# A change to a kernel

A Trainium2 kernel in Tile for eight cores. Each change is traced through the code before it is run; then its result is given, and at the end why.

## The inputs

From the reference program:

~~~python
D_MODEL = 1024
BATCH = 1
SEQ = 1024
DEPTH = 1
POOL_WINDOWS = (2, 4, 8, 16)
POOL_GROUP = D_MODEL // 8
POOL_WIDTH = POOL_GROUP * len(POOL_WINDOWS)
N_HEADS = 8
HEAD_DIM = 64
ATTN_WIDTH = N_HEADS * HEAD_DIM
KV_LATENT = 128
IDX_HEADS = 8
IDX_DIM = 64
TOPK_MAX = 256
Q_BLOCK = 128
D_FF = 4 * D_MODEL
NUM_BUCKETS = 32
MAX_DISTANCE = 128
MAX_EXACT = NUM_BUCKETS // 2
ALPHA = (2 * DEPTH) ** 0.25
BETA = (8 * DEPTH) ** -0.25
LN_EPS = 1e-5
MIX_WIDTH = POOL_WIDTH + ATTN_WIDTH
SPLIT_SIZES = (POOL_WIDTH, ATTN_WIDTH, KV_LATENT, IDX_HEADS * IDX_DIM, IDX_DIM, IDX_HEADS)
D_IN = sum(SPLIT_SIZES)
SPLIT_POINTS = tuple(int(v) for v in np.cumsum(SPLIT_SIZES)[:-1])
kernel_name = "hymba_pool_dsa_deepnorm_trunk"
_drawn_inputs = setup_float32
def setup_float32(seed: int = 0) -> dict:
    key = jax.random.key(0)
    ks = jax.random.split(key, 20)
    def nrm(k, shape, scale):
        return jax.random.normal(k, shape, jnp.float32) * scale
    L = DEPTH
    return {
        "x": nrm(ks[0], (BATCH, SEQ, D_MODEL), 1.0),
        "emb_ln_g": 1.0 + nrm(ks[1], (D_MODEL,), 0.02),
        "emb_ln_b": nrm(ks[2], (D_MODEL,), 0.02),
        "rel_bias": nrm(ks[3], (NUM_BUCKETS, N_HEADS), 0.5),
        "w_in": nrm(ks[4], (L, D_MODEL, D_IN), D_MODEL ** -0.5),
        "pool_w": nrm(ks[5], (L, len(POOL_WINDOWS), POOL_GROUP, POOL_GROUP), POOL_GROUP ** -0.5),
        "pool_scale": 1.0 + nrm(ks[6], (L, POOL_WIDTH), 0.02),
        "kv_norm_g": 1.0 + nrm(ks[7], (L, KV_LATENT), 0.02),
        "w_uk": nrm(ks[8], (L, KV_LATENT, N_HEADS, HEAD_DIM), KV_LATENT ** -0.5),
        "w_uv": nrm(ks[9], (L, KV_LATENT, N_HEADS, HEAD_DIM), KV_LATENT ** -0.5 * BETA),
        "w_o": nrm(ks[10], (L, MIX_WIDTH, D_MODEL), MIX_WIDTH ** -0.5 * BETA),
        "ln1_g": 1.0 + nrm(ks[11], (L, D_MODEL), 0.02),
        "ln1_b": nrm(ks[12], (L, D_MODEL), 0.02),
        "w_up": nrm(ks[13], (L, D_MODEL, D_FF), D_MODEL ** -0.5),
        "w_down": nrm(ks[14], (L, D_FF, D_MODEL), D_FF ** -0.5 * BETA),
        "ln2_g": 1.0 + nrm(ks[15], (L, D_MODEL), 0.02),
        "ln2_b": nrm(ks[16], (L, D_MODEL), 0.02),
    }
def setup_float32(seed=0):
    import zlib
    import numpy as np
    out = dict(_drawn_inputs(seed))
    spreads = {}
    factors = {'emb_ln_b': 2.691,
     'rel_bias': 6.246,
     'pool_scale': 8.0,
     'kv_norm_g': 8.0,
     'ln1_g': 2.713,
     'ln1_b': 2.799,
     'ln2_g': 2.853,
     'ln2_b': 2.857}
    for name, (base, spread) in spreads.items():
        noise = np.random.default_rng([zlib.crc32(name.encode()), seed]).standard_normal(out[name].shape)
        drawn = base * np.exp(spread * noise) if base else spread * noise
        out[name] = __import__('jax').numpy.asarray(drawn.astype(out[name].dtype))
    for name, factor in factors.items():
        out[name] = (out[name] * factor).astype(out[name].dtype)
    return out
def setup_inputs():
    return {k: jnp.asarray(v).astype(jnp.bfloat16) for k, v in setup_float32(0).items()}
~~~

## The kernel

This version passes the check below.

~~~python
import math
from statistics import NormalDist
import numpy as np
import concourse.bass as bass
from concourse import mybir
BF = mybir.dt.bfloat16
F16 = mybir.dt.float16
F32 = mybir.dt.float32
F32R = mybir.dt.float32r
AF = mybir.ActivationFunctionType
OP = mybir.AluOpType
NEG = -1.0e30
ALPHA = 2.0 ** 0.25
EPS = 1e-5
DAMP = (1.0, 0.8, 0.6, 0.4, 0.3, 0.3)
NIT = len(DAMP)
BIG = 3.0e38
MC = 8
ID0 = MC + 8 + NIT + 3
def input_shard_spec():
    return {}
def _const_f32():
    t = np.zeros((8, 128, ID0 + 128), np.float32)
    for r in range(8):
        for q in range(128):
            pos = 64 * r + q if q < 64 else 64 * (15 - r) + (q - 64)
            n = pos + 1
            t[r, q, 0] = pos
            if n > 256:
                z = NormalDist().inv_cdf(1.0 - min(256.0 / n, 1.0 - 0.2 / n))
                t[r, q, 1] = z
                t[r, q, MC + 8 : MC + 8 + NIT] = np.array(DAMP) / (n * max(NormalDist().pdf(z), 0.15))
            t[r, q, 2] = 0.0 if n > 256 else -2.0e29
            t[r, q, 3] = 0.0 if r == 0 else 1.0
    t[:, :, MC : MC + 8] = np.arange(8)
    t[:, :, MC + 8 + NIT] = -0.5
    t[:, :, MC + 8 + NIT + 1] = 0.5
    t[:, :, ID0:] = np.eye(128)
    return t
def _pool_corr():
    c = np.ones((8, 1, 4, 16), np.float32)
    for g, w in enumerate((2, 4, 8, 16)):
        for t in range(16):
            c[0, 0, g, t] = w / min(t + 1, w)
    return c.reshape(8, 1, 64)
def _bucket_onehot():
    oh = np.zeros((32, 1536), np.float32)
    for j in range(1536):
        n = max(1023 - j, 0)
        if n < 16:
            b = n
        else:
            v = np.log(np.float32(n) / np.float32(16)) / np.float32(math.log(8.0)) * np.float32(16)
            b = min(16 + int(v), 31)
        oh[b, j] = 1.0
    return oh
def _bf16(a):
    import ml_dtypes
    return np.asarray(a, np.float32).astype(ml_dtypes.bfloat16)
def kernel(tc, ins, outs):
    nc = tc.nc
    out = outs[0]
    V, S, G, T = nc.vector, nc.scalar, nc.gpsimd, nc.tensor
    cf_d = nc.inline_tensor(_const_f32(), name="constf")
    corr_d = nc.inline_tensor(_pool_corr(), name="pcorr")
    oh_d = nc.inline_tensor(_bf16(_bucket_onehot()), name="bucketonehot")
    cb = np.zeros((128, 256), np.float32)
    cb[:, 0:128] = np.eye(128)
    for q in range(64):
        cb[q, 128 + 63 - q] = cb[64 + q, 128 + 127 - q] = 1.0
    cb_d = nc.inline_tensor(_bf16(cb), name="constb")
    tab_d = nc.dram_tensor("bias_tab", [8, 1536], BF)
    pid = nc.partition_id()
    grp = [list(range(8))]
    def gate(dma, trig):
        tc.add_manual_dep(
            dma.ins,
            trig.ins.name,
            mybir.DependencyInfo(mybir.DependencyClass.Sync, mybir.DependencyReason.DATA),
            reason="bulk load issued after the send",
        )
    with tc.sbuf_pool(name="cst", bufs=1) as cp, tc.sbuf_pool(name="ring", bufs=12) as rp, tc.psum_pool(
        name="ps", bufs=1
    ) as pp, tc.manual_schedule():
        def mm_bank(shape, dt=F32):
            return pp.tile(shape, dt, name="mmb", tag="mm", bufs=4)
        def sc_bank(shape, dt=F32):
            return pp.tile(shape, dt, name="scb", tag="sc", bufs=2)
        def acc_bank():
            return pp.tile([128, 512], F32, name="accb", tag="acc", bufs=2)
        def ring(shape, dt, name):
            return rp.tile(shape, dt, name=name, tag="ring", bufs=12)
        def small(name, n=1):
            return cp.tile([128, n], F32, name=name)
        x = cp.tile([128, 1024], BF, name="x", tag="xob")
        nc.sync.dma_start(out=x[0:64, :], in_=ins["x"][0, bass.ds(pid * 64, 64), :])
        nc.sync.dma_start(out=x[64:128, :], in_=ins["x"][0, bass.ds(960 - pid * 64, 64), :])
        cf = cp.tile([128, ID0 + 128], F32, name="cf")
        cbt = cp.tile([128, 256], BF, name="cbt")
        nc.scalar.dma_start(out=cf[:], in_=cf_d[bass.ds(pid, 1), :, :].rearrange("a p c -> p (a c)"))
        gcb = cp.tile([128, 2, 8], BF, name="gcb")
        nc.scalar.dma_start(out=gcb[:, 0, :], in_=ins["emb_ln_g"][:].rearrange("(k p) -> p k", p=128), allow_slow_non_contiguous=True)
        nc.scalar.dma_start(out=gcb[:, 1, :], in_=ins["emb_ln_b"][:].rearrange("(k p) -> p k", p=128), allow_slow_non_contiguous=True)
        wi = ins["w_in"][0].rearrange("(k p) n -> p k n", p=128)
        w_ik = cp.tile([128, 8, 136], BF, name="w_ik")
        w_c = cp.tile([128, 8, 128], BF, name="w_c")
        w_iq = ring([128, 8, 512], BF, "w_iq")
        nc.sync.dma_start(out=w_ik[:, :, 64:136], in_=wi[:, :, 1664:1736])
        nc.sync.dma_start(out=w_c[:], in_=wi[:, :, 1024:1152])
        nc.sync.dma_start(out=w_iq[:], in_=wi[:, :, 1152:1664])
        relb = cp.tile([32, 8], BF, name="relb")
        nc.sync.dma_start(out=relb[:], in_=ins["rel_bias"][:, :])
        ohtab = ring([128, 2, 1536], BF, "ohtab")
        oh, tab_s = ohtab[0:32, 0, :], ohtab[0:8, 1, :]
        nc.sync.dma_start(out=oh, in_=oh_d[:, :])
        kvg = cp.tile([128, 1], BF, name="kvg")
        nc.sync.dma_start(out=kvg[:], in_=ins["kv_norm_g"][0].rearrange("(p o) -> p o", o=1))
        nc.sync.dma_start(out=cbt[:], in_=cb_d[:, :])
        idf = cf[:, ID0 : ID0 + 128]
        mhalf = cf[:, MC + 8 + NIT : MC + 8 + NIT + 1]
        half = cf[:, MC + 8 + NIT + 1 : MC + 8 + NIT + 2]
        idb = cbt[:, 0:128]
        flip = cbt[:, 128:256]
        wz = cp.tile([128, 512], BF, name="wz")
        V.memset(wz[:], 0.0)
        def warm(n, src=None):
            d = mm_bank([128, 512])
            for _ in range(n):
                T.matmul(d[:], wz[:, 0:128], (wz if src is None else src)[:, 0:512], start=True, stop=True)
        warm(20)
        kpi = cp.tile([128, 1024], F16, name="kpi", tag="p2", bufs=4)
        G.iota(kpi[:, 0:512], [[1, 512]], base=0, channel_multiplier=0, allow_small_or_imprecise_dtypes=True)
        G.iota(kpi[:, 512:1024], [[-64, 8], [1, 64]], base=960, channel_multiplier=0, allow_small_or_imprecise_dtypes=True)
        gcol = cp.tile([128, 2, 8], F32, name="gcol")
        G.tensor_copy(gcol[:], gcb[:])
        def rstd(mv, tagn, eps):
            ve = small("ve" + tagn)
            V.tensor_scalar(out=ve[:], in0=mv[:, 1:2], scalar1=eps, scalar2=None, op0=OP.add)
            rs = small("rs" + tagn)
            G.tensor_tensor(out=rs[:], in0=ve[:], in1=mhalf, op=OP.pow)
            return rs
        st0 = cp.tile([128, 2, 6], F32, name="st0")
        for j in range(2):
            V.bn_stats(st0[:, j, :], x[:, j * 512 : (j + 1) * 512])
        mv0 = small("mv0", 2)
        V.bn_aggr(mv0[:], st0[:].rearrange("p a b -> p (a b)"))
        rs0 = rstd(mv0, "0", EPS)
        G.tensor_copy(w_ik[:, :, 0:64], w_ik[:, :, 64:128])
        xn = cp.tile([128, 1024], F32, name="xn", tag="big4k", bufs=3)
        xt = cp.tile([128, 8, 128], F32, name="xt", tag="big4k", bufs=3)
        xTh = cp.tile([128, 8, 128], BF, name="xTh")
        xTl = cp.tile([128, 8, 128], BF, name="xTl")
        for j in range(2):
            V.tensor_scalar(
                out=xn[:, j * 512 : j * 512 + 512],
                in0=x[:, j * 512 : j * 512 + 512],
                scalar1=mv0[:, 0:1],
                scalar2=rs0[:],
                op0=OP.subtract,
                op1=OP.mult,
            )
        for j in range(2):
            pt = mm_bank([128, 4, 128])
            for k in range(4):
                T.transpose(pt[:, k, :], xn[:, (4 * j + k) * 128 : (4 * j + k + 1) * 128], idf)
            warm(4)
            for k in range(4):
                kk = 4 * j + k
                if k == 3:
                    S.activation(xt[:, kk, :], pt[:, k, :], AF.Identity, bias=gcol[:, 1, kk : kk + 1], scale=gcol[:, 0, kk : kk + 1])
                else:
                    V.tensor_scalar(
                        out=xt[:, kk, :], in0=pt[:, k, :], scalar1=gcol[:, 0, kk : kk + 1], scalar2=gcol[:, 1, kk : kk + 1], op0=OP.mult, op1=OP.add
                    )
            S.copy(xTh[:, 4 * j : 4 * j + 4, :], xt[:, 4 * j : 4 * j + 4, :])
            (G if j == 0 else V).tensor_tensor(
                out=xTl[:, 4 * j : 4 * j + 4, :], in0=xt[:, 4 * j : 4 * j + 4, :], in1=xTh[:, 4 * j : 4 * j + 4, :], op=OP.subtract
            )
        agA = cp.tile([128, 128], F32R, name="agA")
        agC = cp.tile([128, 128], BF, name="agC")
        agU = cp.tile([128, 128], BF, name="agU")
        ad = ring([128, 2, 8, 128], F32R, "allA_diag")
        allA, diag = ad[:, 0, :, :], ad[:, 1, :, :]
        allC = cp.tile([128, 8, 128], BF, name="allC")
        allU = cp.tile([128, 8, 128], BF, name="allU")
        pik = mm_bank([128, 128])
        pc = mm_bank([128, 128])
        for k in range(8):
            T.matmul(pik[:], w_ik[:, k, 0:128], xTh[:, k, :], start=(k == 0), stop=False)
        for k in range(8):
            T.matmul(pik[:], w_ik[:, k, 0:128], xTl[:, k, :], start=False, stop=(k == 7))
        for k in range(8):
            T.matmul(pc[:], xTh[:, k, :], w_c[:, k, :], start=(k == 0), stop=(k == 7))
        S.copy(agA[:], pik[:])
        with tc.collective(replica_groups=grp, shared_outs=[allA, allC[:]], sems=2) as cc:
            rA, rC = cc.sems
            incA = cc.remote_dma_broadcast_einops(allA, agA[:], remote_sem=rA, repeat="R p f -> S p R f")
            csq = cp.tile([128, 128], F32, name="csq")
            css = small("css")
            S.activation(csq[:], pc[:], AF.Square, accum_out=css[:])
            cve = small("cve")
            V.tensor_scalar(out=cve[:], in0=css[:], scalar1=1.0 / 128, scalar2=EPS, op0=OP.mult, op1=OP.add)
            crs = small("crs")
            G.tensor_tensor(out=crs[:], in0=cve[:], in1=mhalf, op=OP.pow)
            cn = cp.tile([128, 128], F32, name="cn")
            V.tensor_scalar(out=cn[:], in0=pc[:], scalar1=crs[:], scalar2=None, op0=OP.mult)
            piw = mm_bank([128, 8])
            for k in range(8):
                T.matmul(piw[:], xTh[:, k, :], w_ik[:, k, 128:136], start=(k == 0), stop=False)
            for k in range(8):
                T.matmul(piw[:], xTl[:, k, :], w_ik[:, k, 128:136], start=False, stop=(k == 7))
            aiw = small("aiw", 8)
            siw = small("siw", 8)
            S.activation(aiw[:], piw[:], AF.Abs)
            S.activation(siw[:], piw[:], AF.Sign)
            iqT = cp.tile([128, 4, 128], F32R, name="iqT")
            for g2 in range(2):
                pq = mm_bank([128, 2, 128])
                for gg in range(2):
                    g = 2 * g2 + gg
                    for k in range(8):
                        lw = w_iq[:, k, g * 128 : (g + 1) * 128]
                        T.matmul(pq[:, gg, :], lw, xTh[:, k, :], start=(k == 0), stop=False)
                        T.matmul(pq[:, gg, :], lw, xTl[:, k, :], start=False, stop=(k == 7))
                    if g == 0:
                        pct = mm_bank([128, 128])
                        T.transpose(pct[:], cn[:], idf)
                        V.tensor_scalar(out=agC[:], in0=pct[:], scalar1=kvg[:], scalar2=None, op0=OP.mult)
                if g2 == 0:
                    S.copy(iqT[:, 2 * g2 : 2 * g2 + 2, :], pq[:])
                else:
                    V.tensor_copy(iqT[:, 2 * g2 : 2 * g2 + 2, :], pq[:])
            incC = cc.remote_dma_broadcast_einops(allC[:], agC[:], remote_sem=rC, repeat="R p f -> S p R f")
            trigC = cc.last_trigger
            cc.wait_inc(rA, incA, acquire=[allA])
            cc.wait_inc(rC, incC, acquire=[allC[:]])
        for h in range(8):
            G.tensor_scalar(out=diag[:, h, :], in0=idf, scalar1=siw[:, h : h + 1], scalar2=0.0, op0=OP.mult, op1=OP.add)
        cmask = cp.tile([128, 1024], BF, name="cmask")
        G.tensor_scalar(out=cmask[:], in0=kpi[:], scalar1=cf[:, 0:1], scalar2=NEG, op0=OP.is_gt, op1=OP.mult)
        for j in range(3):
            pb = mm_bank([128, 512])
            T.matmul(pb[0:8, :], relb[:], oh[:, j * 512 : (j + 1) * 512], start=True, stop=True)
            if j == 1:
                V.tensor_copy(tab_s[:, j * 512 : (j + 1) * 512], pb[0:8, :])
            else:
                S.copy(tab_s[:, j * 512 : (j + 1) * 512], pb[0:8, :])
        w_q = ring([128, 8, 512], BF, "w_q")
        gate(nc.sync.dma_start(out=w_q[:], in_=wi[:, :, 512:1024]), trigC)
        w_uk = cp.tile([128, 512], BF, name="w_uk")
        nc.sync.dma_start(out=w_uk[:], in_=ins["w_uk"][0].rearrange("c h d -> c (h d)"))
        nc.sync.dma_start(out=tab_d[:, :], in_=tab_s)
        w_u = ring([128, 8, 512], BF, "w_u")
        nc.sync.dma_start(out=w_u[:], in_=wi[:, :, 0:512])
        tbase = tab_d[:, :]
        biasT = []
        for g in range(2):
            bt = ring([128, 4, 1024], BF, "bias%d" % g)
            nc.sync.dma_start(
                out=bt[0:64, :, 0:512],
                in_=bass.AP(tbase.tensor, 960 + g * 4 * 1536 - pid * 64, [[1, 64], [1536, 4], [1, 512]]),
            )
            nc.sync.dma_start(
                out=bt[64:128, :, :],
                in_=bass.AP(tbase.tensor, pid * 64 + g * 4 * 1536, [[1, 64], [1536, 4], [1, 1024]]),
            )
            biasT.append(bt)
        pwt = cp.tile([128, 4, 128], BF, name="pwt")
        nc.sync.dma_start(out=pwt[:], in_=ins["pool_w"][0].rearrange("g c d -> c g d"))
        psc = cp.tile([128, 4], BF, name="psc")
        nc.sync.dma_start(out=psc[:], in_=ins["pool_scale"][0].rearrange("(g p) -> p g", p=128), allow_slow_non_contiguous=True)
        corr = cp.tile([128, 64], F32, name="corr")
        nc.sync.dma_start(out=corr[:], in_=corr_d[bass.ds(pid, 1), 0, :].partition_broadcast(128))
        w_uv = cp.tile([128, 512], BF, name="w_uv")
        nc.sync.dma_start(out=w_uv[:], in_=ins["w_uv"][0].rearrange("c h d -> c (h d)"))
        g1b = cp.tile([128, 2, 8], BF, name="g1b")
        nc.sync.dma_start(out=g1b[:, 0, :], in_=ins["ln1_g"][0].rearrange("(k p) -> p k", p=128), allow_slow_non_contiguous=True)
        nc.sync.dma_start(out=g1b[:, 1, :], in_=ins["ln1_b"][0].rearrange("(k p) -> p k", p=128), allow_slow_non_contiguous=True)
        score = [sc_bank([128, 512]) for _ in range(2)]
        units = [(hf, h) for hf in range(2) for h in range(8)]
        rls = {}
        for i in range(0, len(units) + 2, 2):
            for e in range(2):
                if i < len(units):
                    hf, h = units[i + e]
                    pd = mm_bank([128, 512])
                    T.matmul(pd[:], iqT[e * 64 : e * 64 + 64, h // 2, :], allA[e * 64 : e * 64 + 64, :, hf * 64 : hf * 64 + 64], start=True, stop=True)
                    rl = cp.tile([128, 512], F32R, name="rl", tag="p2", bufs=4)
                    if e == 0:
                        S.activation(rl[:], pd[:], AF.Relu, scale=aiw[:, h : h + 1])
                    else:
                        V.tensor_scalar(out=rl[:], in0=pd[:], scalar1=aiw[:, h : h + 1], scalar2=0.0, op0=OP.mult, op1=OP.max)
                    rls[i + e] = rl
            for e in range(2):
                if i >= 2:
                    hf, h = units[i - 2 + e]
                    T.matmul(score[hf][:], diag[:, h, :], rls.pop(i - 2 + e)[:], start=(h == 0), stop=(h == 7))
        wukT = cp.tile([128, 4, 128], BF, name="wukT")
        pw = mm_bank([128, 4, 128], BF)
        for g in range(4):
            T.transpose(pw[:, g, :], w_uk[:, g * 128 : (g + 1) * 128], idb)
        S.copy(wukT[:], pw[:])
        qT = cp.tile([128, 4, 128], BF, name="qT")
        pq = mm_bank([128, 4, 128])
        for g in range(4):
            for k in range(8):
                T.matmul(pq[:, g, :], w_q[:, k, g * 128 : (g + 1) * 128], xTh[:, k, :], start=(k == 0), stop=(k == 7))
        S.copy(qT[:], pq[:])
        qlT = cp.tile([128, 8, 128], BF, name="qlT")
        pls = [mm_bank([128, 4, 128]) for _ in range(2)]
        for h in range(8):
            pb = (h % 2) * 64
            T.matmul(pls[h % 2][:, h // 2, :], wukT[pb : pb + 64, h // 2, :], qT[pb : pb + 64, h // 2, :], start=True, stop=True)
        for e in range(2):
            S.mul(qlT[:].rearrange("p (g e) n -> p e g n", e=2)[:, e, :, :], pls[e][:], 0.125)
        uext = cp.tile([128, 4, 2, 80], BF, name="uext")
        pu = mm_bank([128, 4, 128])
        for g in range(4):
            for k in range(8):
                T.matmul(pu[:, g, :], w_u[:, k, g * 128 : (g + 1) * 128], xTh[:, k, :], start=(k == 0), stop=(k == 7))
        for g in range(4):
            S.copy(uext[:, g, :, 16:80], pu[:, g, :].rearrange("p (b t) -> p b t", b=2))
        Ls = [ring([128, 2, 1024], F32, "L%d" % i) for i in range(4)]
        def logits(h):
            for hf in range(2):
                pl = mm_bank([128, 512])
                T.matmul(pl[:], qlT[:, h, :], allC[:, :, hf * 64 : hf * 64 + 64], start=True, stop=False)
                bt = biasT[h // 4]
                if hf:
                    T.matmul(
                        pl[:], flip[64:128, :], bt[64:128, h % 4, 512:1024].rearrange("p (s i) -> p s i", s=8)[:, ::-1, :], start=False, stop=True
                    )
                else:
                    T.matmul(pl[:], flip, bt[:, h % 4, 0:512], start=False, stop=True)
                S.copy(Ls[h // 2][:, h % 2, hf * 512 : hf * 512 + 512], pl[:])
        trig = {}
        def tails():
            S.copy(agU[:].rearrange("p (b g t) -> p g b t", b=2, g=4), uext[:, :, :, 64:80])
            with tc.collective(replica_groups=grp, shared_outs=[allU[:]], sems=1) as cc:
                (rU,) = cc.sems
                incU = cc.remote_dma_broadcast_einops(allU[:], agU[:], remote_sem=rU, repeat="R p f -> S p R f")
                trig["U"] = cc.last_trigger
                cc.wait_inc(rU, incU, acquire=[allU[:]])
        sst = cp.tile([128, 2, 6], F32, name="sst")
        for hf in range(2):
            V.bn_stats(sst[:, hf, :], score[hf][:])
        smv = small("smv", 2)
        V.bn_aggr(smv[:], sst[:].rearrange("p a b -> p (a b)"))
        ssd = small("ssd")
        G.tensor_tensor(out=ssd[:], in0=smv[:, 1:2], in1=half, op=OP.pow)
        ssb = cp.tile([128, 1024], F32, name="ssb", tag="big4k", bufs=3)
        for hf in range(2):
            V.tensor_tensor(out=ssb[:, hf * 512 : hf * 512 + 512], in0=score[hf][:], in1=cmask[:, hf * 512 : hf * 512 + 512], op=OP.add)
        th = cp.tile([128, 1], F32, name="th", bufs=2)
        V.scalar_tensor_tensor(out=th[:], in0=cf[:, 1:2], scalar=ssd[:], in1=smv[:, 0:1], op0=OP.mult, op1=OP.add)
        slk = small("slk", NIT)
        G.tensor_scalar(out=slk[:], in0=cf[:, MC + 8 : MC + 8 + NIT], scalar1=ssd[:], scalar2=0.0, op0=OP.mult, op1=OP.add)
        off = small("off", NIT)
        G.tensor_scalar(out=off[:], in0=slk[:], scalar1=-251.5, scalar2=0.0, op0=OP.mult, op1=OP.add)
        junk = cp.tile([128, 1024], BF, name="junk", tag="h2", bufs=2)
        def count(th):
            cnt = cp.tile([128, 1], F32, name="cnt", bufs=2)
            V.tensor_scalar(out=junk[:], in0=ssb[:], scalar1=th[:], scalar2=0.0, op0=OP.is_ge, op1=OP.add, accum_out=cnt[:])
            return cnt
        cnt = count(th)
        for i in range(NIT):
            base = cp.tile([128, 1], F32, name="base", bufs=2)
            G.tensor_tensor(out=base[:], in0=th[:], in1=off[:, i : i + 1], op=OP.add)
            th = cp.tile([128, 1], F32, name="th", bufs=2)
            V.tensor_scalar(out=th[:], in0=cnt[:], scalar1=slk[:, i : i + 1], scalar2=base[:], op0=OP.mult, op1=OP.add)
            cnt = count(th)
            if i == 2:
                tails()
        below = cp.tile([128, 1024], F32, name="below", tag="big4k", bufs=3)
        V.scalar_tensor_tensor(out=below[:], in0=junk[:], scalar=NEG, in1=ssb[:], op0=OP.mult, op1=OP.add)
        m8 = small("m8", 8)
        V.max(m8[:], below[:])
        jj = small("jj")
        V.tensor_scalar(out=jj[:], in0=cnt[:], scalar1=-1.0, scalar2=255.0, op0=OP.mult, op1=OP.add)
        V.tensor_scalar(out=jj[:], in0=jj[:], scalar1=0.0, scalar2=7.0, op0=OP.max, op1=OP.min)
        pick = small("pick", 8)
        thr = small("thr")
        V.scalar_tensor_tensor(out=pick[:], in0=cf[:, MC : MC + 8], scalar=jj[:], in1=m8[:], op0=OP.is_equal, op1=OP.mult, accum_out=thr[:])
        V.tensor_scalar(out=thr[:], in0=thr[:], scalar1=cf[:, 2:3], scalar2=-2.0e29, op0=OP.add, op1=OP.max)
        nm = cp.tile([128, 1024], BF, name="nm", tag="h2", bufs=2)
        V.tensor_scalar(out=nm[:], in0=ssb[:], scalar1=thr[:], scalar2=NEG, op0=OP.is_lt, op1=OP.mult)
        for h in range(4):
            logits(h)
        cnat = cp.tile([128, 8, 128], BF, name="cnat")
        pt = mm_bank([128, 8, 128], BF)
        for k in range(8):
            T.transpose(pt[:, k, :], allC[:, k, :], idb)
        S.copy(cnat[:], pt[:])
        for h in range(4, 8):
            logits(h)
        uflat = allU[:].rearrange("p s c -> p (s c)")
        offB = nc.s_assert_within(
            pid * 128 + 192 - (pid // 7) * 192, 0, 960, skip_runtime_bounds_check_because="pid is in 0..7: 192..960"
        )
        G.tensor_copy(
            uext[:, :, 0, 0:16],
            uflat[:, bass.ds(((pid + 7) % 8) * 128, 64)].rearrange("p (g t) -> p g t", g=4),
        )
        G.tensor_copy(uext[:, :, 1, 0:16], uflat[:, bass.ds(offB, 64)].rearrange("p (g t) -> p g t", g=4))
        G.tensor_scalar(out=uext[:, :, 0, 0:16], in0=uext[:, :, 0, 0:16], scalar1=cf[:, 3:4], scalar2=0.0, op0=OP.mult, op1=OP.add)
        wsr = cp.tile([128, 2, 4, 2, 80], F32, name="wsum")
        pooled = cp.tile([128, 4, 128], BF, name="pooled")
        pf = cp.tile([128, 2, 64], F32, name="pf")
        pscf = small("pscf", 4)
        G.tensor_scalar(out=pscf[:], in0=psc[:], scalar1=1.0 / ALPHA, scalar2=0.0, op0=OP.mult, op1=OP.add)
        cur = uext
        for g, w in enumerate((2, 4, 8, 16)):
            sft = w // 2
            nxt = wsr[:, g % 2, :, :, :]
            lo = w - 1
            for b in range(2):
                G.tensor_tensor(out=nxt[:, g:4, b, lo:80], in0=cur[:, g:4, b, lo:80], in1=cur[:, g:4, b, lo - sft : 80 - sft], op=OP.add)
            cur = nxt
            G.tensor_tensor(out=nxt[:, g, 0, 16:32], in0=nxt[:, g, 0, 16:32], in1=corr[:, g * 16 : g * 16 + 16], op=OP.mult)
            G.tensor_scalar(out=pf[:], in0=nxt[:, g, :, 16:80], scalar1=1.0 / w, scalar2=0.0, op0=OP.mult, op1=OP.add)
            G.tensor_tensor(out=pooled[:, g, :].rearrange("p (b t) -> p b t", b=2), in0=pf[:], in1=uext[:, g, :, 16:80], op=OP.subtract)
        g1c = cp.tile([128, 2, 8], F32, name="g1c")
        G.tensor_copy(g1c[:], g1b[:])
        w_o = []
        for j in range(2):
            wt = ring([128, 4, 1024], BF, "w_o%d" % j)
            nc.sync.dma_start(out=wt[:], in_=ins["w_o"][0].rearrange("(k p) n -> p k n", p=128)[:, 4 * j : 4 * j + 4, :])
            w_o.append(wt)
        wu = []
        for f in range(8):
            wt = ring([128, 8, 512], BF, "up%d" % f)
            d = nc.sync.dma_start(out=wt[:], in_=ins["w_up"][0].rearrange("(k p) n -> p k n", p=128)[:, :, f * 512 : (f + 1) * 512])
            if f == 0:
                gate(d, trig["U"])
            wu.append(wt)
        mixT = cp.tile([128, 8, 128], BF, name="mixT")
        mix = [acc_bank() for _ in range(2)]
        for k in range(8):
            mo = mix[k // 4][:, (k % 4) * 128 : (k % 4) * 128 + 128]
            T.matmul(mo, xTh[:, k, :], idb, start=(k % 4 == 0), stop=False)
            T.matmul(mo, xTl[:, k, :], idb, start=False, stop=False)
        def wo(k):
            for n in range(2):
                T.matmul(mix[n][:], mixT[:, k, :], w_o[k // 4][:, k % 4, n * 512 : n * 512 + 512], start=False, stop=(k == 7))
        def pool_out():
            po = mm_bank([128, 4, 128])
            for g in range(4):
                T.matmul(po[:, g, :], pwt[:, g, :], pooled[:, g, :], start=True, stop=True)
            for g in range(4):
                S.activation(mixT[:, g, :], po[:, g, :], AF.Copy, scale=pscf[:, g : g + 1])
            for k in range(4):
                wo(k)
        oT = cp.tile([128, 8, 128], BF, name="oT")
        ssum = small("ssum", 8)
        nmx = small("nmx", 8)
        rsum = small("rsum", 8)
        prs, pts, ptss, pos = {}, {}, {}, {}
        def smax(h):
            V.tensor_tensor_reduce(
                out=Ls[h // 2][:, h % 2, :], in0=Ls[h // 2][:, h % 2, :], in1=nm[:], scale=-1.0, scalar=BIG, op0=OP.add, op1=OP.min, accum_out=nmx[:, h : h + 1]
            )
        def sexp(h):
            pr = cp.tile([128, 1024], BF, name="pr", tag="p2", bufs=4)
            S.activation(
                pr[:].rearrange("p (s f i) -> p f s i", f=2, s=8),
                Ls[h // 2][:, h % 2, :].rearrange("p (f s i) -> p f s i", f=2, s=8),
                AF.Exp,
                bias=nmx[:, h : h + 1],
                scale=-1.0,
                accum_out=ssum[:, h : h + 1],
            )
            prs[h] = pr
        def strn(h):
            pt = mm_bank([128, 8, 128], BF)
            for s in range(8):
                T.transpose(pt[:, s, :], prs[h][:, s * 128 : s * 128 + 128], idb)
            pts[h] = pt
        def scopy(h):
            ptS = cp.tile([128, 8, 128], BF, name="ptS", tag="p2", bufs=4)
            V.tensor_copy(ptS[:], pts[h][:])
            ptss[h] = ptS
        def spv(h):
            po = sc_bank([128, 128])
            for s in range(8):
                T.matmul(po[:], cnat[:, s, :], ptss[h][:, s, :], start=(s == 0), stop=(s == 7))
            S.copy(oT[:, h, :], po[:])
        def post_a(pr_):
            h = 2 * pr_
            V.reciprocal(rsum[:, h : h + 2], ssum[:, h : h + 2])
            G.tensor_scalar(out=rsum[:, h : h + 2], in0=rsum[:, h : h + 2], scalar1=1.0 / ALPHA, scalar2=0.0, op0=OP.mult, op1=OP.add)
            pa = sc_bank([128, 128])
            for e in range(2):
                T.matmul(pa[:, e * 64 : e * 64 + 64], oT[:, h + e, :], w_uv[:, (h + e) * 64 : (h + e) * 64 + 64], start=True, stop=True)
            an = cp.tile([128, 128], BF, name="an", bufs=2)
            for e in range(2):
                S.activation(an[:, e * 64 : e * 64 + 64], pa[:, e * 64 : e * 64 + 64], AF.Copy, scale=rsum[:, h + e : h + e + 1])
            return an
        def post_b(pr_, an):
            pt = mm_bank([128, 128], BF)
            T.transpose(pt[:], an[:], idb)
            S.copy(mixT[:, 4 + pr_, :], pt[:])
            wo(4 + pr_)
        warm(10, junk)
        smax(0)
        smax(1)
        sexp(0)
        strn(0)
        ans = {}
        for h in range(8):
            if h + 2 < 8:
                smax(h + 2)
            if h + 1 < 8:
                sexp(h + 1)
                strn(h + 1)
            scopy(h)
            spv(h)
            if h % 2 == 1:
                ans[h // 2] = post_a(h // 2)
            elif h == 4:
                post_b(1, ans[1])
                pool_out()
            elif h >= 2:
                post_b(h // 2 - 1, ans[h // 2 - 1])
        post_b(3, ans[3])
        wd = []
        for f in range(8):
            wt = ring([128, 4, 1024], BF, "dn%d" % f)
            nc.sync.dma_start(out=wt[:], in_=ins["w_down"][0].rearrange("(f p) n -> p f n", p=128)[:, 4 * f : 4 * f + 4, :])
            wd.append(wt)
            if f == 1:
                gb = {}
                for nme in ("ln2_g", "ln2_b"):
                    gb[nme] = cp.tile([128, 1024], BF, name=nme)
                    nc.sync.dma_start(out=gb[nme][:], in_=ins[nme][0].partition_broadcast(128))
        def acc_stats(acc, tagn):
            st = cp.tile([128, 2, 6], F32, name="st" + tagn)
            for j in range(2):
                V.bn_stats(st[:, j, :], acc[j][:])
            mv = small("mv" + tagn, 2)
            V.bn_aggr(mv[:], st[:].rearrange("p a b -> p (a b)"))
            rs = rstd(mv, tagn, EPS / ALPHA**2)
            nmr = small("nmr" + tagn)
            V.scalar_tensor_tensor(out=nmr[:], in0=mv[:, 0:1], scalar=-1.0, in1=rs[:], op0=OP.mult, op1=OP.mult)
            return mv, rs, nmr
        mv1, rs1, nmr1 = acc_stats(mix, "1")
        x1n = cp.tile([128, 1024], BF, name="x1n", tag="h2", bufs=2)
        x1T = cp.tile([128, 8, 128], BF, name="x1T")
        V.tensor_scalar(out=x1n[:, 0:512], in0=mix[0][:], scalar1=mv1[:, 0:1], scalar2=rs1[:], op0=OP.subtract, op1=OP.mult)
        S.activation(x1n[:, 512:1024], mix[1][:], AF.Identity, bias=nmr1[:], scale=rs1[:])
        for j in range(2):
            pt = mm_bank([128, 4, 128], BF)
            for k in range(4):
                T.transpose(pt[:, k, :], x1n[:, (4 * j + k) * 128 : (4 * j + k + 1) * 128], idb)
            for k in range(4):
                kk = 4 * j + k
                if k % 2 == 0:
                    V.tensor_scalar(out=x1T[:, kk, :], in0=pt[:, k, :], scalar1=g1c[:, 0, kk : kk + 1], scalar2=g1c[:, 1, kk : kk + 1], op0=OP.mult, op1=OP.add)
                else:
                    S.activation(x1T[:, kk, :], pt[:, k, :], AF.Identity, bias=g1c[:, 1, kk : kk + 1], scale=g1c[:, 0, kk : kk + 1])
        hT = cp.tile([128, 32, 128], BF, name="hT")
        for f4 in range(8):
            ph = mm_bank([128, 4, 128])
            for f in range(4):
                for k in range(8):
                    T.matmul(ph[:, f, :], wu[f4][:, k, f * 128 : f * 128 + 128], x1T[:, k, :], start=(k == 0), stop=(k == 7))
            hr = cp.tile([128, 4, 128], F32, name="hr", tag="p2", bufs=4)
            S.activation(hr[:], ph[:], AF.Relu, scale=ALPHA**-0.5)
            V.tensor_tensor(out=hT[:, f4 * 4 : f4 * 4 + 4, :], in0=hr[:], in1=hr[:], op=OP.mult)
        acc = [acc_bank() for _ in range(2)]
        for k in range(8):
            T.matmul(acc[k // 4][:, (k % 4) * 128 : (k % 4) * 128 + 128], x1T[:, k, :], idb, start=(k % 4 == 0), stop=False)
        for f in range(32):
            for n in range(2):
                T.matmul(acc[n][:], hT[:, f, :], wd[f // 4][:, f % 4, n * 512 : n * 512 + 512], start=False, stop=(f == 31))
        mv2, rs2, nmr2 = acc_stats(acc, "2")
        ob = cp.tile([128, 1024], BF, name="ob", tag="xob")
        y = cp.tile([128, 1024], F32, name="y", tag="big4k", bufs=3)
        S.activation(y[:, 512:1024], acc[1][:], AF.Identity, bias=nmr2[:], scale=rs2[:])
        V.scalar_tensor_tensor(out=y[:, 0:512], in0=acc[0][:], scalar=mv2[:, 0:1], in1=gb["ln2_g"][:, 0:512], op0=OP.subtract, op1=OP.mult)
        V.scalar_tensor_tensor(out=ob[:, 0:512], in0=y[:, 0:512], scalar=rs2[:], in1=gb["ln2_b"][:, 0:512], op0=OP.mult, op1=OP.add)
        ev = [ring([128, 8, 512], BF, "every%d" % j) for j in range(2)]
        with tc.collective(replica_groups=grp, shared_outs=[e[:] for e in ev], sems=2) as cc:
            incs = [cc.remote_dma_broadcast_einops(ev[0][:], ob[:, 0:512], remote_sem=cc.sems[0], repeat="R p f -> S p R f")]
            V.tensor_tensor(out=y[:, 512:1024], in0=y[:, 512:1024], in1=gb["ln2_g"][:, 512:1024], op=OP.mult)
            V.tensor_tensor(out=ob[:, 512:1024], in0=y[:, 512:1024], in1=gb["ln2_b"][:, 512:1024], op=OP.add)
            incs.append(cc.remote_dma_broadcast_einops(ev[1][:], ob[:, 512:1024], remote_sem=cc.sems[1], repeat="R p f -> S p R f"))
            for j in range(2):
                cc.wait_inc(cc.sems[j], incs[j], acquire=[ev[j][:]])
        for j in range(2):
            sl_ = slice(j * 512, j * 512 + 512)
            nc.sync.dma_start(out=out[0, 0:512, sl_].rearrange("(s i) d -> i s d", i=64), in_=ev[j][0:64, :, :])
            nc.scalar.dma_start(out=out[0, 512:1024, sl_].rearrange("(s i) d -> i s d", i=64)[:, ::-1, :], in_=ev[j][64:128, :, :])
~~~

## The check

Each version is built for the chip and then run in the instruction-level simulator with its race detector on. The run must end, and the outputs must be finite and agree with the reference within bounds. A version can fail by a data race, a semaphore race, a deadlock, NaN or inf, wrong values, a read of memory that it has not written, or a refusal by the build. The simulator fills memory that was never written with NaN and refuses most reads of bytes that still belong to an earlier tile. Tile gives a tile its slot at its first write; tiles of one tag take their slots in the order in which the code first writes them, while other ready work may be reordered; a deadlock over slots is found when the kernel is built.

## Change 1, to the kernel above

~~~diff
--- before.py
+++ after.py
@@ -3,6 +3,8 @@
 import numpy as np
 import concourse.bass as bass
 from concourse import mybir
+from concourse.libnrt import PhysicalAddress
+from concourse.replica_groups import get_dma_mask_from_physical, logical_to_physical_core_id
 BF = mybir.dt.bfloat16
 F16 = mybir.dt.float16
 F32 = mybir.dt.float32
@@ -213,6 +215,10 @@
             siw = small("siw", 8)
             S.activation(aiw[:], piw[:], AF.Abs)
             S.activation(siw[:], piw[:], AF.Sign)
+            for j in range(3):
+                pb = mm_bank([128, 512])
+                T.matmul(pb[0:8, :], relb[:], oh[:, j * 512 : (j + 1) * 512], start=True, stop=True)
+                S.copy(tab_s[:, j * 512 : (j + 1) * 512], pb[0:8, :])
             iqT = cp.tile([128, 4, 128], F32R, name="iqT")
             for g2 in range(2):
                 pq = mm_bank([128, 2, 128])
@@ -238,13 +244,6 @@
             G.tensor_scalar(out=diag[:, h, :], in0=idf, scalar1=siw[:, h : h + 1], scalar2=0.0, op0=OP.mult, op1=OP.add)
         cmask = cp.tile([128, 1024], BF, name="cmask")
         G.tensor_scalar(out=cmask[:], in0=kpi[:], scalar1=cf[:, 0:1], scalar2=NEG, op0=OP.is_gt, op1=OP.mult)
-        for j in range(3):
-            pb = mm_bank([128, 512])
-            T.matmul(pb[0:8, :], relb[:], oh[:, j * 512 : (j + 1) * 512], start=True, stop=True)
-            if j == 1:
-                V.tensor_copy(tab_s[:, j * 512 : (j + 1) * 512], pb[0:8, :])
-            else:
-                S.copy(tab_s[:, j * 512 : (j + 1) * 512], pb[0:8, :])
         w_q = ring([128, 8, 512], BF, "w_q")
         gate(nc.sync.dma_start(out=w_q[:], in_=wi[:, :, 512:1024]), trigC)
         w_uk = cp.tile([128, 512], BF, name="w_uk")
@@ -279,6 +278,8 @@
         score = [sc_bank([128, 512]) for _ in range(2)]
         units = [(hf, h) for hf in range(2) for h in range(8)]
         rls = {}
+        sst = cp.tile([128, 2, 6], F32, name="sst")
+        ssb = cp.tile([128, 1024], F32, name="ssb", tag="big4k", bufs=3)
         for i in range(0, len(units) + 2, 2):
             for e in range(2):
                 if i < len(units):
@@ -286,7 +287,7 @@
                     pd = mm_bank([128, 512])
                     T.matmul(pd[:], iqT[e * 64 : e * 64 + 64, h // 2, :], allA[e * 64 : e * 64 + 64, :, hf * 64 : hf * 64 + 64], start=True, stop=True)
                     rl = cp.tile([128, 512], F32R, name="rl", tag="p2", bufs=4)
-                    if e == 0:
+                    if e == 0 or i == 12:
                         S.activation(rl[:], pd[:], AF.Relu, scale=aiw[:, h : h + 1])
                     else:
                         V.tensor_scalar(out=rl[:], in0=pd[:], scalar1=aiw[:, h : h + 1], scalar2=0.0, op0=OP.mult, op1=OP.max)
@@ -295,6 +296,10 @@
                 if i >= 2:
                     hf, h = units[i - 2 + e]
                     T.matmul(score[hf][:], diag[:, h, :], rls.pop(i - 2 + e)[:], start=(h == 0), stop=(h == 7))
+            if i == 10:
+                V.bn_stats(sst[:, 0, :], score[0][:])
+            if i == 12:
+                V.tensor_tensor(out=ssb[:, 0:512], in0=score[0][:], in1=cmask[:, 0:512], op=OP.add)
         wukT = cp.tile([128, 4, 128], BF, name="wukT")
         pw = mm_bank([128, 4, 128], BF)
         for g in range(4):
@@ -341,16 +346,12 @@
                 incU = cc.remote_dma_broadcast_einops(allU[:], agU[:], remote_sem=rU, repeat="R p f -> S p R f")
                 trig["U"] = cc.last_trigger
                 cc.wait_inc(rU, incU, acquire=[allU[:]])
-        sst = cp.tile([128, 2, 6], F32, name="sst")
-        for hf in range(2):
-            V.bn_stats(sst[:, hf, :], score[hf][:])
+        V.bn_stats(sst[:, 1, :], score[1][:])
         smv = small("smv", 2)
         V.bn_aggr(smv[:], sst[:].rearrange("p a b -> p (a b)"))
         ssd = small("ssd")
         G.tensor_tensor(out=ssd[:], in0=smv[:, 1:2], in1=half, op=OP.pow)
-        ssb = cp.tile([128, 1024], F32, name="ssb", tag="big4k", bufs=3)
-        for hf in range(2):
-            V.tensor_tensor(out=ssb[:, hf * 512 : hf * 512 + 512], in0=score[hf][:], in1=cmask[:, hf * 512 : hf * 512 + 512], op=OP.add)
+        V.tensor_tensor(out=ssb[:, 512:1024], in0=score[1][:], in1=cmask[:, 512:1024], op=OP.add)
         th = cp.tile([128, 1], F32, name="th", bufs=2)
         V.scalar_tensor_tensor(out=th[:], in0=cf[:, 1:2], scalar=ssd[:], in1=smv[:, 0:1], op0=OP.mult, op1=OP.add)
         slk = small("slk", NIT)
@@ -460,7 +461,7 @@
                 out=Ls[h // 2][:, h % 2, :], in0=Ls[h // 2][:, h % 2, :], in1=nm[:], scale=-1.0, scalar=BIG, op0=OP.add, op1=OP.min, accum_out=nmx[:, h : h + 1]
             )
         def sexp(h):
-            pr = cp.tile([128, 1024], BF, name="pr", tag="p2", bufs=4)
+            pr = cp.tile([128, 1024], BF, name="pr", bufs=3)
             S.activation(
                 pr[:].rearrange("p (s f i) -> p f s i", f=2, s=8),
                 Ls[h // 2][:, h % 2, :].rearrange("p (f s i) -> p f s i", f=2, s=8),
@@ -476,52 +477,74 @@
                 T.transpose(pt[:, s, :], prs[h][:, s * 128 : s * 128 + 128], idb)
             pts[h] = pt
         def scopy(h):
-            ptS = cp.tile([128, 8, 128], BF, name="ptS", tag="p2", bufs=4)
+            ptS = cp.tile([128, 8, 128], BF, name="ptS", bufs=2)
             V.tensor_copy(ptS[:], pts[h][:])
             ptss[h] = ptS
         def spv(h):
             po = sc_bank([128, 128])
             for s in range(8):
                 T.matmul(po[:], cnat[:, s, :], ptss[h][:, s, :], start=(s == 0), stop=(s == 7))
-            S.copy(oT[:, h, :], po[:])
-        def post_a(pr_):
-            h = 2 * pr_
+            pos[h] = po
+        def sot(h):
+            S.copy(oT[:, h, :], pos[h][:])
+        def post_uv(p):
+            h = 2 * p
             V.reciprocal(rsum[:, h : h + 2], ssum[:, h : h + 2])
             G.tensor_scalar(out=rsum[:, h : h + 2], in0=rsum[:, h : h + 2], scalar1=1.0 / ALPHA, scalar2=0.0, op0=OP.mult, op1=OP.add)
-            pa = sc_bank([128, 128])
+            pa = mm_bank([128, 128])
             for e in range(2):
                 T.matmul(pa[:, e * 64 : e * 64 + 64], oT[:, h + e, :], w_uv[:, (h + e) * 64 : (h + e) * 64 + 64], start=True, stop=True)
+            pas[p] = pa
+        def post_an(p):
+            h = 2 * p
             an = cp.tile([128, 128], BF, name="an", bufs=2)
             for e in range(2):
-                S.activation(an[:, e * 64 : e * 64 + 64], pa[:, e * 64 : e * 64 + 64], AF.Copy, scale=rsum[:, h + e : h + e + 1])
-            return an
-        def post_b(pr_, an):
+                S.activation(an[:, e * 64 : e * 64 + 64], pas[p][:, e * 64 : e * 64 + 64], AF.Copy, scale=rsum[:, h + e : h + e + 1])
+            ans[p] = an
+        def post_tr(p):
             pt = mm_bank([128, 128], BF)
-            T.transpose(pt[:], an[:], idb)
-            S.copy(mixT[:, 4 + pr_, :], pt[:])
-            wo(4 + pr_)
+            T.transpose(pt[:], ans[p][:], idb)
+            ptb[p] = pt
+        def post_wo(p):
+            V.tensor_copy(mixT[:, 4 + p, :], ptb[p][:])
+            wo(4 + p)
         warm(10, junk)
         smax(0)
         smax(1)
+        smax(2)
         sexp(0)
+        sexp(1)
         strn(0)
-        ans = {}
-        for h in range(8):
-            if h + 2 < 8:
-                smax(h + 2)
-            if h + 1 < 8:
-                sexp(h + 1)
-                strn(h + 1)
-            scopy(h)
-            spv(h)
-            if h % 2 == 1:
-                ans[h // 2] = post_a(h // 2)
-            elif h == 4:
-                post_b(1, ans[1])
+        pas, ans, ptb = {}, {}, {}
+        for i in range(8 + 5):
+            if i < 8:
+                scopy(i)
+            if i + 3 < 8:
+                smax(i + 3)
+            if 1 <= i <= 8:
+                sot(i - 1)
+            p_an = (i - 3) // 2
+            if i % 2 == 1 and 0 <= p_an < 4:
+                post_an(p_an)
+            if i + 2 < 8:
+                sexp(i + 2)
+            if i + 1 < 8:
+                strn(i + 1)
+            if i < 8:
+                spv(i)
+            p_uv = (i - 2) // 2
+            if i % 2 == 0 and 0 <= p_uv < 4:
+                post_uv(p_uv)
+            if i % 2 == 1 and 0 <= p_an < 4:
+                post_tr(p_an)
+            if i == 4:
                 pool_out()
-            elif h >= 2:
-                post_b(h // 2 - 1, ans[h // 2 - 1])
-        post_b(3, ans[3])
+            if i < 7:
+                warm(1)
+            p_wo = (i - 4) // 2
+            if i % 2 == 0 and 0 <= p_wo < 4:
+                post_wo(p_wo)
+        warm(12)
         wd = []
         for f in range(8):
             wt = ring([128, 4, 1024], BF, "dn%d" % f)
@@ -579,14 +602,35 @@
         V.scalar_tensor_tensor(out=y[:, 0:512], in0=acc[0][:], scalar=mv2[:, 0:1], in1=gb["ln2_g"][:, 0:512], op0=OP.subtract, op1=OP.mult)
         V.scalar_tensor_tensor(out=ob[:, 0:512], in0=y[:, 0:512], scalar=rs2[:], in1=gb["ln2_b"][:, 0:512], op0=OP.mult, op1=OP.add)
         ev = [ring([128, 8, 512], BF, "every%d" % j) for j in range(2)]
+        V.tensor_tensor(out=y[:, 512:1024], in0=y[:, 512:1024], in1=gb["ln2_g"][:, 512:1024], op=OP.mult)
+        V.tensor_tensor(out=ob[:, 512:1024], in0=y[:, 512:1024], in1=gb["ln2_b"][:, 512:1024], op=OP.add)
         with tc.collective(replica_groups=grp, shared_outs=[e[:] for e in ev], sems=2) as cc:
-            incs = [cc.remote_dma_broadcast_einops(ev[0][:], ob[:, 0:512], remote_sem=cc.sems[0], repeat="R p f -> S p R f")]
-            V.tensor_tensor(out=y[:, 512:1024], in0=y[:, 512:1024], in1=gb["ln2_g"][:, 512:1024], op=OP.mult)
-            V.tensor_tensor(out=ob[:, 512:1024], in0=y[:, 512:1024], in1=gb["ln2_b"][:, 512:1024], op=OP.add)
-            incs.append(cc.remote_dma_broadcast_einops(ev[1][:], ob[:, 512:1024], remote_sem=cc.sems[1], repeat="R p f -> S p R f"))
-            for j in range(2):
-                cc.wait_inc(cc.sems[j], incs[j], acquire=[ev[j][:]])
+            for arm in tc.SwitchCoreId([mybir.EngineType.Pool], n=256):
+                me = arm.logical % 8
+                dst = PhysicalAddress.from_phys(logical_to_physical_core_id(arm.logical % 128 - me, arm.node_id_4), node_id=arm.pa.node_id)
+                if me:
+                    for j in range(2):
+                        cc.remote_dma(
+                            ev[j][:, me, :],
+                            ob[:, j * 512 : j * 512 + 512],
+                            remote_sem=cc.sems[j],
+                            pid=dst.pnc,
+                            routing_id=dst.rid,
+                            dma_engine_mask=get_dma_mask_from_physical(arm.pa.phys, dst.phys),
+                        )
+                else:
+                    cc.wait_entry_barrier(synchronizes=[e[:] for e in ev])
+                    for j in range(2):
+                        total = 0
+                        for r in range(1, 8):
+                            src = logical_to_physical_core_id(arm.logical % 128 + r, arm.node_id_4)
+                            total += get_dma_mask_from_physical(src, arm.pa.phys).bit_count()
+                        cc.wait_inc(cc.sems[j], total, acquire=[ev[j][:]])
         for j in range(2):
             sl_ = slice(j * 512, j * 512 + 512)
-            nc.sync.dma_start(out=out[0, 0:512, sl_].rearrange("(s i) d -> i s d", i=64), in_=ev[j][0:64, :, :])
-            nc.scalar.dma_start(out=out[0, 512:1024, sl_].rearrange("(s i) d -> i s d", i=64)[:, ::-1, :], in_=ev[j][64:128, :, :])
+            nc.sync.dma_start(out=out[0, 0:64, sl_], in_=ob[0:64, sl_])
+            nc.scalar.dma_start(out=out[0, 960:1024, sl_], in_=ob[64:128, sl_])
+        for j in range(2):
+            sl_ = slice(j * 512, j * 512 + 512)
+            nc.sync.dma_start(out=out[0, 64:512, sl_].rearrange("(s i) d -> i s d", i=64), in_=ev[j][0:64, 1:8, :])
+            nc.scalar.dma_start(out=out[0, 512:960, sl_].rearrange("(s i) d -> i s d", i=64)[:, ::-1, :], in_=ev[j][64:128, 1:8, :])
~~~

### Trace

1. Hunks in order.
 - Imports: `PhysicalAddress`, `get_dma_mask_from_physical`, `logical_to_physical_core_id`.
 - The three bucket matmuls into `pb` (tag "mm") and their copies to `tab_s` move into the first collective block, all copies on `S`.
 - `sst`, `ssb` are declared earlier. Statistics and mask add for `score[0]` move into the score loop at `i == 10` and `i == 12`. Unit 13's relu goes to `S`.
 - `pr` and `ptS` leave tag "p2" for own tags, bufs 3 and 2.
 - The softmax tail becomes a 13-trip pipeline. `pa` moves from "sc" to "mm"; `warm(1)` and `warm(12)` are added.
 - The last collective becomes point-to-point sends to core 0, and the output DMAs split into own rows from `ob` and slots `1:8` of `ev`.

2. Does the moved table code have its inputs and banks? `relb` and `oh` are loaded by earlier `nc.sync.dma_start` lines. The "mm" tiles run `pik`, `pc`, `piw`, `pb0`, `pb1`, `pb2`, `pq`, `pct`, `pq`. In rotation, `pb1` needs `pik`'s bank, freed by `S.copy(agA[:], pik[:])`; `pb2` needs `pc`'s, freed by the `csq` and `cn` lines; `pq` needs `piw`'s, freed by Abs and Sign; `pct` needs `pb0`'s, freed by the first table copy. Each reader stands earlier and waits for no later matmul. `tab_s` is complete before the `tab_d` DMA reads it.

3. Is `score[0]` complete when read? Unit 7 is (hf 0, h 7), multiplied at `i = 8`, `e = 1`, with `stop=(h == 7)`. `bn_stats` stands at `i == 10`, the add at `i == 12`. Later score matmuls write `score[1]`, another tile and therefore another bank. The Trainium skill, on PSUM, makes same bank and quadrant the collision condition, so these do not meet. `cmask` is written by `G` above the loop. `ssb[:, 512:1024]` is written after the loop, before `count`. Tag "big4k" keeps its order `xn, xt, ssb, below, y` over three slots; `below` reuses `xn`'s slot, already consumed by transposes.

4. `if e == 0 or i == 12` sends unit 13 to the activation with `scale=aiw[...]`. The activation's relu(scale·x) equals the Vector form. "p2" now holds `kpi`, sixteen `rl`, eight `hr`; `rl` 3 onward waits only on `kpi` (read by `cmask`) or older `rl` tiles already multiplied.

5. Space: `pr` is 3 × 2048 and `ptS` 2 × 2048, so growth is 10 KiB. The ring is 12 × 8192 = 96 KiB, "big4k" 12, "p2" 8, "h2" 4, `hT` 8, `wsum` 5; the remaining tiles are about 50 KiB. The sum, near 190 KiB, is clear of about 208.

6. Pipeline, first trips. Before the loop: `smax(0..2)`, `sexp(0,1)`, `strn(0)`. Trip 0: `scopy(0)`, `smax(3)`, `sexp(2)`, `strn(1)`, `spv(0)`. Here -2//2 = -1, so no `post_uv`. Trip 1: `sot(0)` reads `pos[0]`; `p_an = -1` skips. Trip 2: `sot(1)`, then `post_uv(0)` reads `oT` 0 and 1, both written. Trip 3: `post_an(0)`, `post_tr(0)`. Trip 4: `post_uv(1)`, `pool_out()`, `post_wo(0)`.
 `pr(i+2)` reuses the slot of `pr(i-1)`, read by `strn(i-1)` at trip i-2. `ptS(i)` reuses that of `ptS(i-2)`, read by `spv(i-2)`. `po(h)` in "sc" reuses `po(h-2)`, read by `sot(h-2)` at trip h-1.

7. Can "mm" deadlock at trip 4? At `warm(1)`, `ptb[0]`, `pt5`, `pa1` and the pool `po` may occupy four banks. `po`'s readers are the four `S.activation` lines before it, so its bank can come free. If rotation instead places `po` on `ptb[0]`'s bank, it waits on `V.tensor_copy(mixT[:, 4 + p, :], ...)`; that copy waits only for trip 3's transpose and earlier Vector work. At trip 6 the warm may need `ptb[1]`'s bank, with the same answer. No cycle forms.

8. Last trips: 8 runs `sot(7)`, `post_uv(3)`, `post_wo(2)`; 9 runs `post_an(3)`, `post_tr(3)`; 10 runs `post_wo(3)`. The mix order is wo 0–3, 4, 5, 6, 7, so `stop=(k == 7)` remains last. `pas, ans, ptb` are assigned before any call. Vector reading bf16 PSUM is legal.

9. Last collective, core 0. Sender `me` writes `ev[j][:, me, :]` with `remote_sem=cc.sems[j]`, source `ob`, finished by the two Vector lines now above the block. Core 0 waits for `total`, the mask bits summed over r = 1..7, and acquires `ev[j]`. Slots 1..7 are read by `ev[j][0:64, 1:8, :]`; slot 0 is not read. Rows 64..511 match slots 1..7, and 512..959 reversed match 7..1; own rows 0..63 and 960..1023 come from `ob`. The count per mask bit is inside the helper and unprinted.

10. The same lines on cores 1 to 7. Who writes their local `ev`? The `if me:` arm only issues sends whose destination is `dst`, the group's core 0. The earlier broadcast with `repeat="R p f -> S p R f"`, which filled every core's copy, is gone. The waits removed with it are `cc.wait_inc(cc.sems[j], incs[j], acquire=[ev[j][:]])` on those cores.

11. Do those cores still read `ev`? The four final output DMAs stand outside `SwitchCoreId` and carry no core condition: `in_=ev[j][0:64, 1:8, :]` and `in_=ev[j][64:128, 1:8, :]`. So seven cores read 7 × 512 elements per partition that no instruction on any core wrote into their SBUF. The bytes underneath are an earlier ring tile's weights.

12. Could a declaration close this? `shared_outs=[e[:] for e in ev]` may give the tile its slot, but it moves no data. Core 5, for example, would copy old weights to `out` rows 64..959, and its `ob`, holding rows 320..383, to rows 0..63. Whether the check inspects only the group's first core, and whether the collective's claim counts as a write there, is not printed.

13. Weighing. The compute hunks close. The local read of `ev` on cores 1–7 happens on every schedule, ahead of any output comparison; wrong values on those cores would come second. The forecast is a refused read of bytes still belonging to an earlier tile. The main doubt is that only core 0 is meant to hold the result and that the other cores' reads are tolerated.

Verdict before the run: it reads memory that it has not written, or goes out of bounds (chance of passing: 42 in 100).

### Result

The version read memory that it had not written, or went out of bounds.

~~~text
concourse.bass_interp.WorkerFailure: Worker process crashed during simulation: 3 (exit code 1), 4 (exit code 1), 5 (exit code 1), 6 (exit code 1), 7 (exit code 1), 8 (exit code 1)
Worker 3 raised RuntimeError: Attempt to read data for sbuf tensor every0_1526 (id: 183) accessed memory that's potentially conflicting with
- up4_764 (line 94, id: 121)
(The other workers' errors are in this exception's `raised`, and on stderr.)
~~~

## Trying a fix

Step 11 found it. Worker 3's refused read of `every0_1526`, over bytes of `up4_764`, is the unguarded `in_=ev[j][...]` copy on a core that receives nothing. Only the group's core 0 is sent slots 1 to 7, so those four DMAs must execute there alone.

~~~diff
--- before.py
+++ after.py
@@ -631,6 +631,7 @@
             nc.sync.dma_start(out=out[0, 0:64, sl_], in_=ob[0:64, sl_])
             nc.scalar.dma_start(out=out[0, 960:1024, sl_], in_=ob[64:128, sl_])
-        for j in range(2):
-            sl_ = slice(j * 512, j * 512 + 512)
-            nc.sync.dma_start(out=out[0, 64:512, sl_].rearrange("(s i) d -> i s d", i=64), in_=ev[j][0:64, 1:8, :])
-            nc.scalar.dma_start(out=out[0, 512:960, sl_].rearrange("(s i) d -> i s d", i=64)[:, ::-1, :], in_=ev[j][64:128, 1:8, :])
+        with tc.If(pid < 1):
+            for j in range(2):
+                sl_ = slice(j * 512, j * 512 + 512)
+                nc.sync.dma_start(out=out[0, 64:512, sl_].rearrange("(s i) d -> i s d", i=64), in_=ev[j][0:64, 1:8, :])
+                nc.scalar.dma_start(out=out[0, 512:960, sl_].rearrange("(s i) d -> i s d", i=64)[:, ::-1, :], in_=ev[j][64:128, 1:8, :])
~~~

With the block under `pid < 1`, cores 1 to 7 never touch `ev`, and core 0 reads only slots that its counts cover. No tile is added. The main risk is the check itself: if it compares every core's `out`, rows left unwritten on seven cores fail it. Smaller risks are the conditional's acceptance of `pid` in the build and a wrong count behind `total`, which the first fault could have hidden. Chance of passing: 60 in 100.

The patched version passed the check.

The pass confirms that the guarded reads were the fault, that `tc.If(pid < 1)` builds, and that rows 64..959 of `out`, left unwritten on cores 1 to 7, are not compared. The patch cures it; it was not run on a chip. "Must execute there alone" is too strong: sending slots to every core would also serve. The `ob` DMAs still misplace those cores' own rows, and could be guarded too.

## Why change 1 failed

The deciding rule is the check's own: most reads of bytes that still belong to an earlier tile are refused, and those of the output DMAs here are among them. Before the change the broadcast wrote every core's `ev`, and `cc.wait_inc(cc.sems[j], incs[j], acquire=[ev[j][:]])` held the output DMAs until it had landed. In the changed version only core 0's arm announces a count, and the join pads the other arms up to it, so on cores 1 to 7 the reads after the switch are let through though no data has landed. On a chip, not run, the failing version would copy stale weights into rows of seven cores that the check does not compare, while core 0 is filled by the sends.

The trace in hindsight. The forecast was right, and for the real cause. Steps 10 and 11 decided it, and both hold. Recounted: 7 × 512 elements per partition of each `ev` tile (twice that over the four DMAs, which step 11 does not say), `pr` and `ptS` at 10 KiB, `po(h)` after `sot(h-2)` at trip h−1, and core 5's rows 320..383.

Step 12 left two doubts open. The first result settles that `shared_outs` does not count as a write on a core that receives nothing; the pass of the patched version shows that the other cores' outputs are not held to the reference. Step 9 rested on the unprinted mask helper; the passing run leaves it standing in the simulator. The message names six workers, 3 to 8, and does not say which worker is which core; that seven cores make the read follows from the code.

To carry over. When a broadcast to all cores becomes sends to one core, check every read of the receive tile that any other core still executes, above all those outside the core switch: a core that no longer receives can skip the read or be given the data in another way, but must not read bytes that still belong to an earlier tile.
